# A change to a kernel

A Trainium2 kernel in raw Bass. Each change is traced through the code before it is run; then its result is given, and at the end why.

## The inputs

From the reference program:

~~~python
D_MODEL = 1024
BATCH = 1
SEQ = 256
DEPTH = 2
GRID_W = 64
CTX_LEN = 256
N_MIXERS = 4
EPS = 1e-6
ROPE_THETA = 10000.0
Q_BLOCK = 128
FNET_GROUPS = 8
FNET_GROUP_DIM = D_MODEL // FNET_GROUPS
DIFF_HEAD_DIM = 64
DIFF_HEADS = D_MODEL // (2 * DIFF_HEAD_DIM)
HGRN_EXPAND = 128
HGRN_HEADS = D_MODEL // HGRN_EXPAND
HGRN_HEAD_V = D_MODEL // HGRN_HEADS
HGRN_FORGET_DIM = HGRN_HEADS * HGRN_EXPAND
HGRN_CHUNK = 64
GQA_HEAD_DIM = 128
GQA_Q_HEADS = D_MODEL // GQA_HEAD_DIM
GQA_KV_HEADS = 2
GQA_GROUP = GQA_Q_HEADS // GQA_KV_HEADS
D_FF = -(-8 * D_MODEL // (3 * 256)) * 256
N_FNET_LAYERS = len(range(0, DEPTH, N_MIXERS))
N_DIFF_LAYERS = len(range(1, DEPTH, N_MIXERS))
N_HGRN_LAYERS = len(range(2, DEPTH, N_MIXERS))
N_GQA_LAYERS = len(range(3, DEPTH, N_MIXERS))
DEPTH_2 = 1
N_META = 16
MLA_HEADS = 8
MLA_NOPE = 128
MLA_ROPE = 64
MLA_V = 128
MLA_Q_RANK = 256
MLA_KV_RANK = 256
MLA_WIDTH = MLA_HEADS * MLA_V
ROPE_BASE = 10000.0
NA_HEADS = 16
NA_HEAD_DIM = 64
def setup_inputs(seed=0):
    out = dict(first_inputs(seed))
    for name, value in second_inputs(seed + 1).items():
        if name != "x":
            out[name + "_2"] = value
    return out
def setup_inputs(seed=0):
    import zlib
    import numpy as np
    out = dict(_drawn_inputs(seed))
    spreads = {}
    factors = {'fnet_b_out': 7.473,
     'diff_q_gain': 8.0,
     'diff_k_gain': 8.0,
     'diff_lambda': 2.975,
     'diff_subln_gain': 5.308,
     'norm_w_2': 5.962,
     'q_lat_norm_w_2': 8.0,
     'kv_lat_norm_w_2': 8.0,
     'mla_qn_w_2': 8.0,
     'mla_qpe_w_2': 8.0,
     'mla_kn_w_2': 8.0,
     'mla_kpe_w_2': 8.0,
     'na_q_norm_w_2': 8.0,
     'na_k_norm_w_2': 8.0,
     'na_meta_bias_2': 3.872}
    for name, (base, spread) in spreads.items():
        noise = np.random.default_rng([zlib.crc32(name.encode()), seed]).standard_normal(out[name].shape)
        drawn = base * np.exp(spread * noise) if base else spread * noise
        out[name] = jnp.asarray(drawn.astype(out[name].dtype))
    for name, factor in factors.items():
        out[name] = (out[name] * factor).astype(out[name].dtype)
    return out
~~~

## The kernel

This version passes the check below. Parts that the changes do not touch are left out, as marked.

~~~python
import math
from contextlib import ExitStack
import numpy as np
import concourse.bass as bass
from concourse import mybir
F32 = mybir.dt.float32
F32R = mybir.dt.float32r
ACT = mybir.ActivationFunctionType
ALU = mybir.AluOpType
AX_X = mybir.AxisListType.X
P = 128
D = 1024
KD = D // P
L = 256
# ... lines 15 to 24 left out
N_META = 16
# ... lines 26 to 30 left out
RAW_SLOTS = 4
SPLIT_SLOTS = 4
AHEAD = SPLIT_SLOTS
SLAB = 2048
# ... lines 35 to 43 left out
KEYS = (NEAR + N_META, 2 * N_META + NEAR)
KEYS_AT = (0, NEAR)
# ... lines 46 to 101 left out
    at, out = 0, {}
# ... lines 103 to 107 left out
G = slab_starts()
DQ_G = [G["diff_qv"] + 2 * s for s in range(4)]
DV_G = [G["diff_qv"] + 2 * s + 1 for s in range(4)]
NAV_G = [G["mix"] + 2 * s for s in range(3)] + [G["nav3"]]
# ... lines 112 to 122 left out
    _group.update(first=len(ADA_SLABS), pairs_before=sum(x["n"] for x in ADA_GROUPS[:_g]))
# ... lines 124 to 132 left out
def build(nc, d, out):
    with ExitStack() as ctx:
        def sb(name, shape, dt=F32):
            return ctx.enter_context(nc.sbuf_tensor(name, shape, dt))
        def sem(name):
            return ctx.enter_context(nc.semaphore(name))
        ps = ctx.enter_context(nc.psum_tensor("ps", [P, 8, 512], F32))
        x_lat = sb("x_lat", [P, KD, L])
        x_ctx = sb("x_ctx", [P, KD, LC])
        x_meta = sb("x_meta", [P, KD, N_META])
        HW = L2 + L
# ... lines 144 to 147 left out
        raw = sb("raw", [P, RAW_SLOTS, SLAB])
# ... lines 149 to 155 left out
        nrm = sb("nrm", [P, 2, HW])
        t1 = sb("t1", [P, L2])
# ... lines 158 to 181 left out
        T, at = {}, 0
# ... lines 183 to 185 left out
        def view(at, n, pattern=None, **kw):
# ... lines 187 to 233 left out
        x_ctx_flat = x_ctx[:].rearrange("p k n -> p (k n)")
# ... lines 235 to 237 left out
        wTs = x_ctx_flat[:, 2 * L:4 * L].rearrange("p (c n) -> p c n", c=2)
        wT2 = x_ctx_flat[:, 0:4 * L].rearrange("p (c j n) -> p c j n", c=2, j=2)
        wTm = x_ctx_flat[0:32 + N_META, 4 * L:5 * L]
        def nv_side(rows, at, n):
            if at < 512:
                return tab[rows, ROTARY_AT + at:ROTARY_AT + at + n]
            return x_ctx_flat[rows, 6 * L + at - 512:6 * L + at - 512 + n]
        def nv_of(t, at, n):
            if t < 2:
                return nv_real[:, t, at:at + n]
            return nv_side(slice(0, N_META), at, n)
# ... lines 249 to 255 left out
        def par_of(name, k=0, n=1):
            at = N_ADA + PAR_AT[name] + k
            return par[:, at:at + n]
# ... lines 259 to 272 left out
        landed = [sem(f"slab_landed_{i}") for i in range(RAW_SLOTS)]
# ... lines 274 to 290 left out
        v_ch = sem("dve_chain")
# ... lines 292 to 312 left out
        s_unit = sem("unit_done")
        s_usq = sem("unit_squared")
        s_usum = sem("unit_summed")
# ... lines 316 to 321 stand in the diff
        s_ex = sem("exp_done")
        s_lam = sem("lambda_applied")
# ... lines 324 to 349 left out
        def positive(eng, s, value):
            if type(value) is int and value <= 0:
                return
            eng.wait_ge(s, value)
        def raw_half(at):
            g, half = divmod(at, 2)
            v = raw[:, g % RAW_SLOTS, :]
# ... lines 357 to 377 left out
        def split_half(which, at):
            _, n, k = raw_half(at)
            v = which[:, at % SPLIT_SLOTS, 0:n]
            return v.rearrange("p (k n) -> p k n", k=k) if k > 1 else v
        def round_half(act, q, at):
            act.wait_ge(landed[at // 2 % RAW_SLOTS], 2 * (q - at) + 16 * (at // 2 // RAW_SLOTS + 1))
            positive(act, used, q - SPLIT_SLOTS + 1)
# ... lines 385 to 387 left out
        def split_low(dve, q, at):
            dve.wait_ge(rounded, q + 1)
            for v, place in half_parts(at):
                ins = nc.vector.tensor_tensor(place(wl), v, place(wh).bitcast(F32), ALU.subtract)
# ... lines 392 to 397 stand in the diff
            return which[:, at % SPLIT_SLOTS, 0:k * n].rearrange("p (k n) -> p k n", k=k)
        def product(o, w_hi, w_lo, m_hi, m_lo, first, last, **kw):
# ... lines 400 to 410 left out
        def mod_parts(layer, n, ctx_too):
            sec = 0 if n == 0 else 3
            parts = [(lambda k: x_lat[:, k, :], 0, L, lambda k: gsc[:, layer, n, k, 0:1],
                      lambda k: ada[:, layer, sec * KD + k, 0:1])]
            if ctx_too:
# ... lines 416 to 427 stand in the diff
                    ah, al),
        }
        BASE, SPLIT_BASE, at = {}, {}, 0
        at_s = 0
        for name, (tiles, *_rest) in NORMS.items():
            BASE[name], SPLIT_BASE[name] = at, at_s
            at += tiles
            at_s += tiles if _rest[2] is not None else 0
        ORDER = list(NORMS)
        SUMS = {"ffn0": [(5, 0, NT)], "diff": [(0, 0, NT)], "ffn1": [(7, 0, L)],
# ... lines 438 to 443 left out
        def norm_square(act, name, k):
            _, _, parts, _, _ = NORMS[name]
# ... lines 446 to 450 left out
            elif k >= 2:
                act.wait_ge(s_sum, b + k - 1)
            at = 0
            for src, _, w, _, _ in parts:
                ins = nc.scalar.activation(sq[:, k % 2, at:at + w], src(k), ACT.Square)
                at += w
            ins.then_inc(s_sq, 1)
        def norm_rstd(act, link, name):
            tiles, dim, parts, _, _ = NORMS[name]
            n = sum(p[2] for p in parts)
            act.wait_ge(s_sum, BASE[name] + tiles)
            for bank, a, b in SUMS[name]:
                ins = nc.scalar.activation(rstd[:, 1, a:b], ps[:, bank, 0:b - a], ACT.Ln, bias=eps_c[:, 0:1],
# ... lines 464 to 476 stand in the diff
        def norm_act(act, link, name):
            for k in range(NORMS[name][0]):
                norm_square(act, name, k)
            norm_rstd(act, link, name)
            if NORMS[name][3] is not None:
                norm_round(act, name)
        def norm_dve(dve, name):
            tiles, _, parts, hi, lo = NORMS[name]
            b, sb_ = BASE[name], SPLIT_BASE[name]
            dve.wait_ge(s_rstd, ORDER.index(name) + 1)
            positive(dve, s_h, b)
            def scaled(k):
                if k >= 2:
# ... lines 490 to 496 stand in the diff
                ins.then_inc(s_mul, 1)
            def shifted(k):
                dve.wait_ge(s_mul, b + k + 1)
# ... lines 500 to 507 stand in the diff
                        ins = nc.vector.scalar_tensor_tensor(
                            out=lo[:, k, off:off + w], in0=src, scalar=shift(k) if shift else 0.0,
                            in1=hi[:, k, off:off + w].bitcast(F32), op0=ALU.add, op1=ALU.subtract)
# ... lines 511 to 517 left out
        def squares_added(pool, name):
            n = sum(p[2] for p in NORMS[name][2])
            for k in range(1, N_ADDED):
                pool.wait_ge(s_sq, BASE[name] + k + 1)
                if k == 1:
                    positive(pool, s_sum, BASE[name])
# ... lines 524 to 526 left out
                nc.gpsimd.tensor_tensor(sq_acc[:, 0:n], first, sq[:, k % 2, 0:n], ALU.add).then_inc(s_added, 1)
        def norm_sum(pe, name, k):
            tiles, _, parts, _, _ = NORMS[name]
            if name in GATHERED and k < N_ADDED:
                if k == N_ADDED - 1:
                    pe.wait_ge(s_added, added_before(name, k))
                    bank, a, b = SUMS[name][0]
                    nc.tensor.matmul(ps[:, bank, 0:b - a], T["ones"], sq_acc[:, a:b], start=True, stop=False)\
# ... lines 535 to 537 left out
            for bank, a, b in SUMS[name]:
                ins = nc.tensor.matmul(ps[:, bank, 0:b - a], T["ones"], sq[:, k % 2, a:b], start=(k == 0),
# ... lines 540 to 544 left out
        def unit(kind, q, k, col, cols, width, frees, **kw):
            return dict(kind=kind, q=q, k=k, col=col, cols=cols, w=width, frees=frees, **kw)
        def seg(dst, a, b):
            return (dst, a, b)
        DIFF_UNITS, LAT_UNITS, GATE_UNITS, MLA_UNITS, NA_GATE_UNITS, NA_UNITS = [], [], [], [], [], []
        for h in range(8):
            DIFF_UNITS.append(unit("head", 2 * G["diff_k"] + h, KD, 0, P, NT, 1,
                                   red="half", dim=64, gain="dk", rope=("cos_d", "sin_d", L),
                                   out=[seg(dk[:, h, L:NT], L, NT)], dst=dk[:, h, 0:L]))
        for s in range(4):
            for h in (2 * s, 2 * s + 1):
                DIFF_UNITS.append(unit("head", 2 * DQ_G[s] + h % 2, KD, 0, P, L, 1,
                                       red="half", dim=64, gain="dq", rope=("cos_d", "sin_d", L), out=[],
                                       dst=dq[:, h, :]))
            for t in range(4):
                DIFF_UNITS.append(unit("token", 2 * DV_G[s] + 1, KD, 0, 256, P, 2 * (t == 3), tok=t * P,
                                       dst=dv[:, t, s * 256:(s + 1) * 256]))
        LAT_UNITS.append(unit("head", 2 * G["kpe"] + 1, KD, 0, P, L2, 2, red="half", dim=64,
                              gain="kpe", rope=("cos_m", "sin_m", L2), out=[],
                              dst=[(slice(0, 64), slice(0, L2), kp[0:64, :]),
                                   (slice(64, P), slice(0, L), kp[64:P, N_META:L2]),
                                   (slice(64, P), slice(L, L2), kp[64:P, 0:N_META])]))
        for m in range(2):
            LAT_UNITS.append(unit("copy", 2 * G["lat"] + m, KD, 0, P, L, 1, dst=lat32[:, m, 0:L]))
        for m in range(2):
            LAT_UNITS.append(unit("copy", 2 * G["lat"] + 2 + m, KD, 0, P, L2, 1, dst=lat32[:, m, L:HW]))
        hd = MLA_NOPE + MLA_ROPE
        def query_units(f):
            q = 2 * UQ_G[f // 2] + f % 2
            return [unit("head", q, 2, j * MLA_NOPE, P, L, 0, red="ones", dim=128, gain="qn", rope=None,
                         out=[seg(qn[:, 2 * f + j, :], 0, L)], src=0) for j in range(2)] + \
                   [unit("head", q, 2, 2 * MLA_NOPE, P, L, 1, red="half", dim=64, gain="qpe",
                         rope=("cos_m", "sin_m", L), out=[], dst=qp[:, f, :], src=0)]
        def key_value_units(h2):
            q = 2 * UKV_G[h2 // 2] + h2 % 2
            keys = [unit("head", q, 2, j * 256, P, L2, 0, red="ones", dim=128, gain="kn", rope=None,
                         out=[seg(kn[:, 2 * h2 + j, :], 0, L2)] if j == 0 else
                         [seg(kn[:, 2 * h2 + j, 0:N_META], L, L2), seg(kn[:, 2 * h2 + j, N_META:L2], 0, L)],
                         src=L) for j in range(2)]
            values = [unit("token", q, 2, None, 256, P if t < 2 else N_META, int(t == 2), tok=L + t * P, src=L,
                           dst=mv[:, t, h2 * 256:(h2 + 1) * 256] if t < 2 else
# ... lines 586 to 593 stand in the diff
            second, third = na_v[s][1:]
            ahead = [na_v[s + 1][0]] if s < 2 else []
            if s < 2:
# ... lines 597 to 604 left out
        for m in range(8):
            GATE_UNITS.append(unit("silu", 2 * G["gmla"] + m, KD, 0, P, L, 1, dst=mg[:, m, :]))
        for m in range(8):
            NA_UNITS.append(unit("head", 2 * G["naq"] + m, KD, 0, P, L, 1, red="half",
                                 dim=64, gain="naq", rope=None, out=[seg(nq[:, m, :], 0, L)]))
        for m in range(8):
            NA_UNITS.append(unit("head", 2 * G["nak"] + m, KD, 0, P, L2, 1, red="half",
# ... lines 612 to 624 stand in the diff
                n_unit += 1
                n_mid += not u["frees"]
                u["mid"] = n_mid
                if u["kind"] == "head":
                    u["h"] = n_head
                    n_head += 1
# ... lines 631 to 640 stand in the diff
            for i, u in enumerate(phase):
                u["bank"] = u.get("bank", banks[i % len(banks)])
                u["lag"] = 2 if phase is MLA_UNITS else 1
                u["prev"] = last_in.get(u["bank"])
                last_in[u["bank"]] = u
        ROPED = [u for u in ALL_UNITS if u.get("rope")]
        def unit_out(u):
            bank = u["bank"]
            if u["kind"] == "token":
                return ps[0:u["w"], bank, 0:u["cols"]]
            return ps[0:u["cols"], bank, 0:u["w"]]
        def unit_done(eng, u):
            if u["frees"]:
                eng.wait_ge(used, u["q"] + 1)
            else:
                eng.wait_ge(s_unit, u["mid"])
        def unit_start(pe, u, first_of_half):
            if first_of_half:
                pe.wait_ge(split, u["q"] + 1)
            v = u["prev"]
# ... lines 661 to 675 stand in the diff
                        return tile_of(w, q, 2, 512)[:, k, :].rearrange("p (h two e) -> p h two e", h=2,
                                                                        two=2)[:, :, 1, :]
# ... lines 678 to 682 left out
                nc.tensor.matmul(oo, mh[:, k, tok], cols(wh), start=first, stop=False)
                nc.tensor.matmul(oo, mh[:, k, tok], cols(wl), start=False, stop=False)
                ins = nc.tensor.matmul(oo, ml[:, k, tok], cols(wh), start=False, stop=last)
            elif q == 2 * G["kpe"] + 1:
                at = q - 1 + k // 4
                m = slice(off, off + u["w"])
                ins = product(o, tile_of(wh, at, 4, P)[:, k % 4, :], tile_of(wl, at, 4, P)[:, k % 4, :],
                              mh[:, k, m], ml[:, k, m], first, last)
            else:
# ... lines 692 to 694 left out
                m = slice(off, off + u["w"])
# ... lines 696 to 701 left out
        def units_pe(pe, phase, h_base=None, before=0):
            lag = phase[0]["lag"]
            for i in range(len(phase) + lag):
                if i == 0 and h_base is not None:
                    for u in phase[:2]:
                        unit_start(pe, u, True)
                    for k in range(KD):
                        pe.wait_ge(s_h, h_base + k + 1)
                        for u in phase[:2]:
                            unit_tile(u, k)
                elif before <= i < len(phase) and (i > 1 or h_base is None):
                    unit_start(pe, phase[i], i == 0 or phase[i - 1]["q"] != phase[i]["q"])
                    for k in range(phase[i]["k"]):
                        unit_tile(phase[i], k)
                if i >= lag and phase[i - lag]["kind"] == "head":
                    u = phase[i - lag]
                    h, m = u["h"], u["cols"]
                    pe.wait_ge(s_usq, h + 1)
                    positive(pe, s_urs, h - 1)
                    nc.tensor.matmul(ps[0:m, 3 + h % 2, 0:u["w"]], T[u["red"]][0:m, 0:m],
                                     sq[0:m, h % 2, 0:u["w"]], start=True, stop=True).then_inc(s_usum, 1)
        def halves_after(phase, i):
            halves = []
            if 1 <= i <= len(phase) and phase[i - 1]["frees"] == 2:
                halves.append(phase[i - 1]["q"])
            if i < len(phase) and phase[i]["frees"]:
                halves.append(phase[i]["q"] + 1 - phase[i]["frees"])
            return halves
        def units_act(act, link, phase, halves=True):
            lag = phase[0]["lag"]
            for i in range(len(phase) + lag):
                if i < len(phase):
                    u = phase[i]
                    unit_done(act, u)
                    if u["kind"] == "head":
# ... lines 737 to 743 stand in the diff
                                ins = nc.scalar.activation(place, unit_out(u)[:, c * P:(c + 1) * P], f)
                        else:
                            ins = nc.scalar.activation(u["dst"], unit_out(u), f)
                        ins.then_inc(s_ucp, 1)
                if i >= lag and phase[i - lag]["kind"] == "head":
                    u = phase[i - lag]
                    m, w = u["cols"], u["w"]
                    act.wait_ge(s_usum, u["h"] + 1)
                    positive(act, s_unrm, u["h"] - 1)
                    inverse = rstd[0:m, u["h"] % 2, 0:w]
                    link(nc.scalar.activation(inverse, ps[0:m, 3 + u["h"] % 2, 0:w], ACT.Ln,
                                              bias=eps_c[0:m, 0:1], scale=1.0 / u["dim"]))
# ... lines 756 to 761 stand in the diff
                if i >= lag and phase[i - lag]["kind"] == "head":
                    u = phase[i - lag]
                    m = u["cols"]
                    o = unit_out(u)
                    dve.wait_ge(s_urs, u["h"] + 1)
                    outs = list(u["out"])
                    if u["rope"]:
# ... lines 769 to 772 left out
                        outs.append((nrm[0:m, u["h"] % 2, 0:w], 0, w))
                    for dst, a, b in outs:
                        ins = nc.vector.scalar_tensor_tensor(
                            out=dst, in0=o[:, a:b], scalar=par_of(u["gain"])[0:m, :], in1=rstd[0:m, u["h"] % 2, a:b],
                            op0=ALU.mult, op1=ALU.mult)
                    ins.then_inc(s_unrm, 1)
                if i >= lag and phase[i - lag].get("rope"):
                    u = phase[i - lag]
# ... lines 781 to 783 left out
                    positive(dve, s_urdy, u["r"])
                    tile = nrm[0:m, u["h"] % 2, 0:w]
                    places = u["dst"] if type(u["dst"]) is list else [(slice(0, m), slice(0, w), u["dst"])]
# ... lines 787 to 789 left out
                        mark(nc.vector.tensor_tensor(turned[to], tile[at], T[sin][at, 0:w], ALU.mult))
                    link(nc.vector.tensor_tensor(t1[0:m, 0:w], tile, T[cos][0:m, 0:w], ALU.mult))
# ... lines 792 to 797 stand in the diff
            if done:
                dve.wait_ge(s_urdy, done[-1]["r"] + 1)
# ... lines 800 to 826 left out
        def att_pe(pe, a, tail, last_unit):
            for i in range(a["steps"] + 6):
# ... lines 829 to 840 left out
                if i % 2 == 1 and 0 <= (i - 5) // 2 < a["heads"]:
# ... lines 842 to 844 left out
                    if h == 0:
                        pe.wait_ge(s_ucp, 16)
                    if h % a["pair"] == 0:
                        positive(pe, s_on, a["g0"] + f - 1)
                    part = P // a["pair"]
                    row = h % a["pair"] * part
                    plan = chunk_plan(a["keys"])
                    for j, (_, n) in enumerate(plan):
                        ins = nc.tensor.matmul(o_psum(a, f)[row:row + part, :], values_of(a, h, j, n),
# ... lines 854 to 857 left out
                if 2 <= i < a["steps"] + 2:
                    j0 = i - 2
                    pe.wait_ge(s_w, a["s0"] + j0 + 1)
                    if j0 == 1:
                        pe.wait_ge(s_ucp, 16)
                    positive(pe, s_trc, a["s0"] + j0 - 1)
# ... lines 864 to 873 left out
        def att_act(act, link, a, last_unit):
            diff = a["name"] == "diff"
            for i in range(a["steps"] + 10):
# ... lines 877 to 880 left out
                if i < a["steps"]:
                    for c in range(a["maps"]):
                        act.wait_ge(s_mx, a["s0"] + i + 1)
                        src = ps[:, score_bank(a, i, c), 0:a["keys"]]
# ... lines 885 to 934 left out
        def att_dve(dve, link, mark, a, last_unit):
# ... lines 936 to 940 left out
            def weights(i, inverted):
                j = i % deep
                dve.wait_ge(v_ch, inverted)
                if diff:
# ... lines 945 to 949 left out
                    nc.vector.scalar_tensor_tensor(out=exp[:, j, 0, 0:n], in0=exp[:, j, 1, 0:n],
                                                   scalar=rc[:, j, 1:2], in1=exp[:, j, 0, 0:n],
                                                   op0=ALU.mult, op1=ALU.add).then_inc(s_w, 1)
# ... lines 953 to 1058 left out
        def mla_dve(dve, link, mark):
            for r in range(3):
                link(nc.vector.memset(exm[:, r, L2:PAIR], 0.0))
            for i in range(MLA_STEPS + 6):
# ... lines 1063 to 1074 left out
                if i % 2 == 1 and 0 <= (i - 5) // 2 < 4:
                    f = (i - 5) // 2
                    dve.wait_ge(s_pv, MLA_H0 + f + 1)
                    positive(dve, s_os, MLA_G0 + f - 1)
# ... lines 1079 to 1087 left out
        PART_AT, parts = {}, [(g, k) for g in range(4) for k in range(4)]
        for i, n in zip(range(4, 16), (1, 2, 1, 2, 1, 1, 1, 2, 1, 2, 1, 1)):
            PART_AT[i], parts = parts[:n], parts[n:]
        assert not parts
        ROUND_AT = {2: [-2], 3: [-1], 13: [0], 14: [1], 15: [2], 16: [3]}
        def latent_part(pe, g, k):
# ... lines 1094 to 1108 left out
            elif k == 3:
                ins.then_inc(s_fill, 1)
        def latent_added(dve, g):
# ... lines 1112 to 1116 left out
            nc.vector.tensor_tensor(tile, ps[:, 7, :], tile, ALU.add).then_inc(s_part, 1)
        def na_pe(pe, tail):
            pe.wait_ge(s_gap, 1)
            for i in range(NA_STEPS + 4):
                if i == 2:
                    units_pe(pe, NA_UNITS[-1:])
# ... lines 1123 to 1131 left out
                if 2 <= i < NA_STEPS + 2:
                    j0 = i - 2
# ... lines 1134 to 1140 stand in the diff
                        nc.tensor.transpose(ps[:, 4 + j0 % 2, c * P:(c + 1) * P],
                                            ex3[:, j0 % 3, c, main:main + P], T["ident"])
# ... lines 1143 to 1147 left out
                    latent_part(pe, g, k)
                if i % 2 == 0 and 0 <= (i - 4) // 2 < 8:
# ... lines 1150 to 1155 stand in the diff
                    for c in range(2):
                        nc.tensor.matmul(ps[64 * c:64 * c + 64, 6, 0:L], nv_side(slice(0, 112), head[c].start, NA_DIM),
# ... lines 1158 to 1165 left out
        def na_act(act, link):
            for i in range(NA_STEPS + 5):
                if i == 2:
                    units_act(act, link, NA_UNITS[-1:], False)
# ... lines 1170 to 1193 left out
        def na_dve(dve, link, mark):
            nc.vector.memset(wTs[0:112, :, :], 0.0).then_inc(s_sides, 1)
            dve.wait_ge(s_gap, 2)
            for i in range(NA_STEPS + 6):
# ... lines 1198 to 1200 left out
                if i < NA_STEPS:
                    f, t = divmod(i, 2)
                    n, off = KEYS[t], KEYS_AT[t]
# ... lines 1204 to 1206 left out
                    for c in range(2):
                        if t == 0:
                            dve.wait_ge(s_bias, 2 * f + c + 1)
                        nc.vector.tensor_tensor_reduce(
                            out=ex3[:, i % 3, c, 0:n], in0=ps[:, (i % 2) * 2 + c, 0:n],
                            in1=bias[:, (2 * f + c) % 4, off:off + n], scale=-1.0, scalar=3.0e38,
                            op0=ALU.add, op1=ALU.min, accum_out=nm[:, i % 3, c:c + 1]).then_inc(s_mx, 1)
                if 1 <= i <= NA_STEPS:
                    j = i - 1
                    n = KEYS[j % 2]
                    dve.wait_ge(s_ex, NA_M0 + 2 * (j + 1))
                    dve.wait_ge(v_ch, mark(nc.vector.reciprocal(rc[:, j % 3, 0:2], sm[:, j % 3, 0:2])))
# ... lines 1219 to 1224 stand in the diff
                    if f >= 2:
                        dve.wait_ge(s_os, NA_G0 + f - 1)
                    nc.vector.tensor_tensor(nrm[:, f % 2, 0:L], ps[:, 6, 0:L], ng[:, f, :],
# ... lines 1228 to 1264 left out
        def _(sp):
            def load(g, src, k, n):
                load_slab(sp, g, g, src, k, n)
            sp.dma_start(rows[0:N_PAR, P:2 * P], d["params"]).then_inc(s_rows, 16)
            sp.dma_start(tab[:, 0:FIRST], d["tables"][:, 0:FIRST]).then_inc(s_rows, 16)
            sp.dma_start(rows[0:N_ADA, 0:P], d["b_ada"]).then_inc(s_rows, 16)
            for a, src in enumerate((d["x"], d["ctx"])):
                sp.dma_start(xin[:, 2 * a:2 * a + 2, :], src[0].rearrange("(t p) n -> p t n", p=P))\
                    .then_inc(s_xin[a], 16)
            sp.dma_start(meta_in[0:N_META, :], d["meta_tokens_2"]).then_inc(s_xin[2], 16)
            sp.dma_start(big[:, TRIG_AT:TRIG_AT + FOURIER], d["fourier"]).then_inc(s_four, 16)
            def ada_load(i):
# ... lines 1277 to 1279 left out
                if before:
                    sp.wait_ge(s_adau, before[-1] + 1)
                elif slab["slot"] in ("x0", "x1"):
                    sp.wait_ge(s_f1, KD)
                elif slab["slot"] in ("ab0", "ab1", "tables"):
                    sp.wait_ge(s_f2, KD)
                elif slab["slot"] == "free":
                    sp.wait_ge(s_turn, 1)
                layer, block = divmod(group["at"] + slab["p"] * group["step"], 6 * KD)
                sp.dma_start(ada_slot(slab["slot"]),
# ... lines 1290 to 1297 left out
            for s in range(2):
                sp.wait_ge(s_adau, s + 1)
                fnet_load(s)
            ada_loads(4, 10)
            for s in (2, 3):
                sp.wait_ge(s_adau, 4 + s + 1)
# ... lines 1304 to 1331 left out
            def ffn1(i, t, at):
                for j in range(2):
                    load_slab(sp, G["ffn1_in"] + 2 * t + j, at + j,
                              d["ffn_w_in"][1, :, bass.ds(t * 256 + j * D_FF, 256)], KD, 256)
            ffn1(0, 0, G["ffn1_in"])
            with sp.Fori(0, 5) as i:
# ... lines 1338 to 1346 left out
            def na_value_load(s):
                load(NAV_G[s], w_in[0, :, IN_NAV + s * 256:IN_NAV + (s + 1) * 256], KD, 256)
# ... lines 1349 to 1361 left out
            sp.wait_ge(s_fov, 2)
# ... lines 1363 to 1365 left out
            sp.dma_start(rows_of(0, 0, D), big[:, 0:D]).then_inc(s_out, 16)
            for c in range(2):
                sp.wait_ge(s_fov, 3 + c)
                sp.dma_start(rows_of(1, c * 512, 512), big[:, D + c * 512:D + (c + 1) * 512])\
                    .then_inc(s_out, 16)
            sp.wait_ge(s_out, 48)
        @block.gpsimd
        def _(pool):
# ... lines 1374 to 1376 left out
            def late_both(i, layer, col):
                for j in range(4):
                    if type(i) is int and i == 0:
# ... lines 1380 to 1384 left out
            def late_one(i):
                for j in range(4):
                    for v in range(2):
                        buf = (2 * j + v) % 4
                        if type(i) is int and i == 0 and j < 2:
# ... lines 1390 to 1396 left out
            pool.dma_start(meta_b[:, :], bass.AP(tensor=d["meta_bias"].tensor, offset=0,
                                                 ap=[[0, P], [1, NA_HEADS * N_META]])).then_inc(s_metab, 16)
# ... lines 1399 to 1407 left out
            def side_values(at, n):
                pool.dma_start(nv_side(slice(32, 64), at, n), nv_real[96:P, 0, at:at + n]).then_inc(s_side, 16)
# ... lines 1410 to 1416 stand in the diff
            nc.gpsimd.memset(nkx[:, :, NEAR + N_META:NEAR + 2 * N_META], 0.0).then_inc(s_gap, 1)
            nc.gpsimd.memset(bias[:, :, NEAR + N_META:NEAR + 2 * N_META], MASKED).then_inc(s_gap, 1)
# ... lines 1419 to 1426 left out
            for h in range(NA_HEADS):
                s = h % 4
# ... lines 1429 to 1435 stand in the diff
                    at = RUNS_AT + (NA_HEADS - 1 - h) * RUN + REL_C * (ROWS - 1) + NEAR_C - 1 + t * SHIFT_C
                    run = bass.AP(tensor=big, offset=at, ap=[[13824, P], [-1, NEAR_C], [-REL_C, ROWS]])
                    mask = bass.AP(tensor=tab, offset=sum(list(TABLE_COLS.values())[:N_KEPT - 1]) + t * NEAR_C,
                                   ap=[[KEPT, P], [1, NEAR_C], [0, ROWS]])
                    to = t * (NEAR + 2 * N_META)
                    ins = nc.gpsimd.tensor_tensor(bias[:, s, to:to + NEAR].rearrange("p (c r) -> p c r", r=ROWS),
                                                  run, mask, ALU.add)
                ins.then_inc(s_bias, 1)
        @block.scalar
        def _(act):
            def link(ins):
                a_count[0] += 1
                ins.then_inc(a_ch, 1)
                act.wait_ge(a_ch, a_count[0])
# ... lines 1450 to 1453 left out
            link(nc.scalar.activation(cond[:, :], par_of("c", 0, 2 * KD), ACT.Silu))
# ... lines 1455 to 1470 left out
            for part in range(2):
                c = slice(part * 512, (part + 1) * 512)
# ... lines 1473 to 1496 left out
            for m, q in enumerate(FNET_OUT_Q):
# ... lines 1498 to 1500 left out
                nc.scalar.activation(ex[:, m % 2, 0, :], ps[:, m % 4, :], ACT.Identity, scale=1.0,
                                     bias=par_of("fnet_b", m)).then_inc(s_opa, 1)
# ... lines 1503 to 1509 left out
            def silu_gate(i, j, n, gtile, q):
                act.wait_ge(used, q + 1)
                positive(act, s_act, gtile + 2 * i + j - 1)
                nc.scalar.activation(nrm[:, j, 0:n], ps[:, j, 0:n], ACT.Silu).then_inc(s_silu, 1)
# ... lines 1514 to 1588 left out
            act.wait_ge(s_ucp, LAT_UNITS[-1]["c"] + 1)
# ... lines 1590 to 1605 left out
        def _(dve):
            def link(ins):
                v_count[0] += 1
                ins.then_inc(v_ch, 1)
                dve.wait_ge(v_ch, v_count[0])
# ... lines 1611 to 1634 left out
            def ada_group_out(gi):
# ... lines 1636 to 1638 left out
                nc.vector.tensor_tensor(
# ... lines 1640 to 1642 left out
                    ALU.add).then_inc(s_adav, n)
# ... lines 1644 to 1646 left out
            def late_out():
# ... lines 1648 to 1656 left out
                nc.vector.tensor_tensor(
# ... lines 1658 to 1660 left out
                    ALU.add).then_inc(s_adav, LATE_BOTH + 2 * LATE_ONE)
# ... lines 1662 to 1671 left out
            def add_halves(part):
                c = slice(part * 512, (part + 1) * 512)
                for a in range(2):
                    dve.wait_ge(s_second, 2 * part + a + 1)
# ... lines 1676 to 1678 left out
                    dve.wait_ge(s_halves, 4 * part + 2 * a + 1)
                    nc.vector.scalar_tensor_tensor(out=half_sum[a][:, c], in0=first, scalar=r, in1=half_sum[a][:, c],
                                                   op0=ALU.mult, op1=ALU.add).then_inc(s_halves, 1)
# ... lines 1682 to 1693 left out
            def inner_scaled(g):
# ... lines 1695 to 1702 left out
                nc.vector.scalar_tensor_tensor(out=first, in0=ada[:, 0, g:g + 2, :], scalar=math.sqrt(L / P),
                                               in1=first, op0=ALU.mult, op1=ALU.add).then_inc(s_f1s, 2)
            def outer_split(g):
# ... lines 1706 to 1714 left out
                nc.vector.tensor_tensor(m[:, :, L - 1:P:-1], cos[:, :, 1:P], sin, ALU.add).then_inc(s_f2d, 1)
# ... lines 1716 to 1904 left out
            for b in range(4):
# ... lines 1906 to 1911 left out
                nc.vector.tensor_tensor(big[:, b * 512:(b + 1) * 512], ps[:, b, :],
                                        x_tok[:, b // 2, b % 2 * 512:(b % 2 + 1) * 512], ALU.add).then_inc(s_fov, 1)
        @block.tensor
        def _(pe):
# ... lines 1916 to 2133 left out
            def ffn0_turn(i, at, h_base=None, between=None):
                first = i * 4 + q
                positive(pe, s_silu, i * 2)
                half_ffn(first, at, NT, 0, h_base, between)
                positive(pe, s_act, i * 2)
                half_ffn(first + 2, at + 2, NT, 2, between=(lambda: ada_turn(4)) if h_base is not None else None)
# ... lines 2140 to 2157 left out
            pe.wait_ge(s_ucp, 14)
# ... lines 2159 to 2171 left out
            def ffn1_turn(i, at, h_base=None):
                first = i * 4 + q1
                positive(pe, s_silu, i * 2 + KF)
                half_ffn(first, at, L, 0, h_base)
                positive(pe, s_act, i * 2 + KF)
# ... lines 2177 to 2196 left out
            pe.wait_ge(s_xta, 1)
            units_pe(pe, MLA_UNITS)
# ... lines 2199 to 2204 stand in the diff
                    u = NA_GATE_UNITS[i - MLA_STEPS]
                    unit_start(pe, u, True)
# ... lines 2207 to 2210 left out
            units_pe(pe, NA_UNITS[:-1])
            pe.wait_ge(s_unrm, max(u["h"] for u in NA_UNITS if u["kind"] == "head") + 1)
            pe.wait_ge(s_ucp, NA_GATE_UNITS[-1]["c"] + 1)
# ... lines 2214 to 2241 left out
def kernel(**inputs):
# ... lines 2243 to 2259 left out
    arrays = {
        "tables": kept, "fourier": fourier, "params": params, "b_ada": flat("b_ada", N_ADA, P),
        "meta_bias": flat("na_meta_bias_2", NA_HEADS * N_META),
# ... lines 2263 to 2269 left out
    d = {n[3:]: nc.dram_tensor(n, a.shape, mybir.dt.from_np(a.dtype), kind="ExternalInput").ap()
         for n, a in arrays.items()}
    out = nc.dram_tensor("out_0", (1, L, D), F32, kind="ExternalOutput").ap()
# ... lines 2273 to 2275 left out
~~~

## The check

Each version is built for the chip and then run in the instruction-level simulator with its race detector on. The run must end, and the outputs must be finite and agree with the reference within bounds. A version can fail by a data race, a semaphore race, a deadlock, NaN or inf, wrong values, a read of memory that it has not written, or a refusal by the build. The simulator fills memory that was never written with NaN and refuses most reads of bytes that still belong to an earlier tile.

## Change 1, to the kernel above

~~~diff
--- before.py
+++ after.py
@@ -316,6 +316,7 @@
         s_urs = sem("unit_rstd")
         s_unrm = sem("unit_normed")
         s_ucp = sem("unit_copied")
+        s_meta = sem("meta_values_summed")
         s_urdy = sem("unit_ready")
         s_sc = sem("scores_done")
         s_mx = sem("row_max")
@@ -392,6 +393,9 @@
             ins.then_inc(split, 1)
         def load_slab(sp, g, at, src, k, n):
             positive(sp, split, 2 * (g - RAW_SLOTS + 1))
+            for u in META_UNITS:
+                if type(g) is int and u["q"] // 2 == g - RAW_SLOTS:
+                    unit_done(sp, u)
             sp.dma_start(raw[:, at % RAW_SLOTS, 0:k * n].rearrange("p (k n) -> p k n", k=k),
                          src.rearrange("(k p) n -> p k n", p=P)).then_inc(landed[at % RAW_SLOTS], 16)
         def tile_of(which, at, k, n):
@@ -416,12 +420,14 @@
                 parts.append((lambda k: x_ctx[:, k, :], L, LC, lambda k: gsc[:, layer, n, k, 1:2],
                               lambda k: ada[:, layer, sec * KD + k, 1:2]))
             return parts
+        def meta_of(k):
+            return x_meta[:, k, :]
         NORMS = {
             "ffn0": (KD, D, mod_parts(0, 1, True), hh, hl),
             "diff": (KD, D, mod_parts(1, 0, True), hh, hl),
             "ffn1": (KD, D, mod_parts(1, 1, False), hh, hl),
             "second": (KD, D, [(lambda k: x_lat[:, k, :], 0, L, lambda k: par_of("norm_w", k), None),
-                               (lambda k: x_meta[:, k, :], L, N_META, lambda k: par_of("norm_w", k), None)],
+                               (meta_of, L, N_META, lambda k: par_of("norm_w", k), None)],
                        hh, hl),
             "lat": (2, MLA_RANK, [(lambda k: lat32[:, k, 0:L], 0, L, lambda k: par_of("q_lat", k), None),
                                   (lambda k: lat32[:, k, L:HW], L, L2, lambda k: par_of("kv_lat", k), None)],
@@ -464,13 +470,15 @@
                                            scale=1.0 / dim)
             link(ins)
             nc.scalar.activation(rstd[:, 0, 0:n], rstd[:, 1, 0:n], ACT.Exp, scale=-0.5).then_inc(s_rstd, 1)
+        def norm_place(src, k, at, w):
+            return src(k) if src is meta_of else nrm[:, k % 2, at:at + w]
         def norm_round(act, name):
             tiles, _, parts, hi, _ = NORMS[name]
             for k in range(tiles):
                 act.wait_ge(s_mul, BASE[name] + k + 1)
                 at = 0
-                for _, off, w, _, shift in parts:
-                    ins = nc.scalar.activation(hi[:, k, off:off + w], nrm[:, k % 2, at:at + w], ACT.Identity,
+                for src, off, w, _, shift in parts:
+                    ins = nc.scalar.activation(hi[:, k, off:off + w], norm_place(src, k, at, w), ACT.Identity,
                                                bias=shift(k) if shift else 0.0)
                     at += w
                 ins.then_inc(s_hh, 1)
@@ -490,7 +498,7 @@
                     dve.wait_ge(s_h, b + k - 1)
                 at = 0
                 for src, _, w, scale, _ in parts:
-                    ins = nc.vector.scalar_tensor_tensor(out=nrm[:, k % 2, at:at + w], in0=src(k),
+                    ins = nc.vector.scalar_tensor_tensor(out=norm_place(src, k, at, w), in0=src(k),
                                                          scalar=scale(k), in1=rstd[:, 0, at:at + w],
                                                          op0=ALU.mult, op1=ALU.mult)
                     at += w
@@ -500,8 +508,8 @@
                 if hi is not None:
                     dve.wait_ge(s_hh, sb_ + k + 1)
                 at = 0
-                for _, off, w, _, shift in parts:
-                    src = nrm[:, k % 2, at:at + w]
+                for part, off, w, _, shift in parts:
+                    src = norm_place(part, k, at, w)
                     if hi is None:
                         ins = nc.vector.tensor_scalar(h32[:, k, off:off + w], src, shift(k), None, ALU.add)
                     else:
@@ -586,8 +594,8 @@
                            [mv[32 * c:32 * c + N_META, 2, (2 * h2 + c) * P:(2 * h2 + c + 1) * P] for c in range(2)]) for t in range(3)]
             return keys + values
         def na_value_units(s):
-            return [unit("token", 2 * NAV_G[s] + 1, KD, 0, 256, P if t < 2 else N_META, 2 * (t == 2), tok=t * P,
-                         dst=nv_of(t, s * 256, 256)) for t in range(3)]
+            return [unit("token" if t < 2 else "meta", 2 * NAV_G[s] + 1, KD, 0, 256, P if t < 2 else N_META,
+                         2 * (t == (1 if s < 3 else 2)), tok=t * P, dst=nv_of(t, s * 256, 256)) for t in range(3)]
         na_v = [na_value_units(s) for s in range(4)]
         MLA_UNITS.append(na_v[0][0])
         for s in range(4):
@@ -612,13 +620,13 @@
                                  dim=64, gain="nak", rope=None,
                                  out=[seg(nkx[:, m, NEAR:NEAR + N_META], L, L2), seg(nkx[:, m, 0:NEAR], 0, NEAR),
                                       seg(nkx[:, m, NEAR + 2 * N_META:], L - NEAR, L)]))
-        for u, bank in zip(na_v[3], (5, 6, 5)):
+        for u, bank in zip(na_v[3], (6, 5, 6)):
             NA_UNITS.append(dict(u, bank=bank))
         for m in range(8):
             NA_GATE_UNITS.append(unit("silu", 2 * G["gna"] + m, KD, 0, P, L, 1, dst=ng[:, m, :]))
         DIFF_UNITS[-2]["bank"], DIFF_UNITS[-1]["bank"] = 6, 5
         PHASES = [DIFF_UNITS, LAT_UNITS, GATE_UNITS, MLA_UNITS, NA_GATE_UNITS, NA_UNITS]
-        n_unit = n_head = n_rope = n_copy = n_mid = 0
+        n_unit = n_head = n_rope = n_copy = n_mid = n_meta = 0
         for phase in PHASES:
             for u in phase:
                 u["u"] = n_unit
@@ -631,10 +639,14 @@
                     if u["rope"]:
                         u["r"] = n_rope
                         n_rope += 1
+                elif u["kind"] == "meta":
+                    u["v"] = n_meta
+                    n_meta += 1
                 else:
                     u["c"] = n_copy
                     n_copy += 1
         ALL_UNITS = [u for phase in PHASES for u in phase]
+        META_UNITS = [u for u in ALL_UNITS if u["kind"] == "meta"]
         last_in = {}
         for phase in PHASES:
             banks = (0, 1, 2, 5, 6, 7) if phase is MLA_UNITS else (0, 1, 2)
@@ -661,15 +673,20 @@
             if v:
                 if v["kind"] == "head":
                     pe.wait_ge(s_unrm, v["h"] + 1)
+                elif v["kind"] == "meta":
+                    pe.wait_ge(s_meta, v["v"] + 1)
                 else:
                     pe.wait_ge(s_ucp, v["c"] + 1)
         def unit_tile(u, k):
             mh, ml = (ah, al) if "src" in u else (hh, hl)
             off = u.get("src", 0)
-            o = unit_out(u)
             q = u["q"]
             first, last = k == 0, k == u["k"] - 1
-            if u["kind"] == "token":
+            o = unit_out(u) if u["kind"] != "meta" else None
+            if u["kind"] == "meta":
+                ins = nc.tensor.matmul(ps[32 * (k % 4):32 * (k % 4) + N_META, u["bank"], 0:256], x_meta[:, k, :],
+                                       raw[:, q // 2 % RAW_SLOTS, k * 256:(k + 1) * 256], start=(k < 4), stop=(k >= 4))
+            elif u["kind"] == "token":
                 tok = slice(u["tok"], u["tok"] + u["w"])
                 if u["col"] is None:
                     def cols(w):
@@ -737,7 +754,7 @@
                         positive(act, s_usum, u["h"] - 1)
                         nc.scalar.activation(sq[0:u["cols"], u["h"] % 2, 0:u["w"]], unit_out(u),
                                              ACT.Square).then_inc(s_usq, 1)
-                    else:
+                    elif u["kind"] != "meta":
                         f = ACT.Silu if u["kind"] == "silu" else ACT.Copy
                         if type(u["dst"]) is list:
                             for c, place in enumerate(u["dst"]):
@@ -756,6 +773,15 @@
                     nc.scalar.activation(inverse, inverse, ACT.Exp, scale=-0.5).then_inc(s_urs, 1)
                 for q in halves_after(phase, i) if halves else ():
                     round_next(act, q)
+        def meta_summed(dve, link, u):
+            unit_done(dve, u)
+            part = [ps[32 * j:32 * j + N_META, u["bank"], 0:256] for j in range(4)]
+            so_far = [x_ctx_flat[32 * j:32 * j + N_META, 5 * L:6 * L] for j in range(4)]
+            positive(dve, s_meta, u["v"])
+            link(nc.vector.tensor_copy(so_far[1], part[0]))
+            for j in (1, 2):
+                link(nc.vector.tensor_tensor(so_far[j + 1], part[j], so_far[j], ALU.add))
+            nc.vector.tensor_tensor(u["dst"], part[3], so_far[3], ALU.add).then_inc(s_meta, 1)
         def units_dve(dve, link, mark, phase):
             lag = phase[0]["lag"]
             for i in range(len(phase) + lag):
@@ -792,6 +818,8 @@
                     for r, n, place in places:
                         ins = nc.vector.tensor_tensor(place, t1[r, n], turned[r, n], ALU.add)
                     ins.then_inc(s_urdy, 1)
+                if i < len(phase) and phase[i]["kind"] == "meta":
+                    meta_summed(dve, link, phase[i])
                 for q in halves_after(phase, i):
                     split_next(dve, q)
             done = [u for u in phase if u.get("rope")]
@@ -1134,7 +1162,7 @@
                     main, side, n = (0, P, 48) if j0 % 2 == 0 else (64, 0, 64)
                     pe.wait_ge(s_w, NA_S0 + j0 + 1)
                     if j0 == 1:
-                        pe.wait_ge(s_ucp, NA_UNITS[-1]["c"] + 1)
+                        pe.wait_ge(s_ucp, NA_UNITS[-2]["c"] + 1)
                     if j0 >= 2:
                         pe.wait_ge(s_trc, NA_S0 + j0 - 1)
                     for c in range(2):
@@ -1150,6 +1178,8 @@
                     f = (i - 4) // 2
                     pe.wait_ge(s_trc, NA_S0 + 2 * f + 2)
                     pe.wait_ge(s_side, 96 if f < 6 else 144)
+                    if f == 0:
+                        pe.wait_ge(s_meta, 4)
                     if f >= 1:
                         pe.wait_ge(s_on, NA_G0 + f)
                     head = [slice((2 * f + c) * NA_DIM, (2 * f + c + 1) * NA_DIM) for c in range(2)]
@@ -1219,6 +1249,8 @@
                     nc.vector.tensor_tensor(ex3[:, j % 3, :, 0:n], ex3[:, j % 3, :, 0:n],
                                             bass.AP(tensor=rc, offset=2 * (j % 3), ap=[[6, P], [1, 2], [0, n]]),
                                             ALU.mult).then_inc(s_w, 1)
+                if i == 2:
+                    meta_summed(dve, link, NA_UNITS[-1])
                 if i % 2 == 1 and 0 <= (i - 5) // 2 < 8:
                     f = (i - 5) // 2
                     dve.wait_ge(s_pv, NA_H0 + f + 1)
@@ -1410,7 +1442,8 @@
                 pool.dma_start(nv_side(slice(64, 96), at, n), nv_real[0:32, 1, at:at + n]).then_inc(s_side, 16)
                 pool.dma_start(nv_side(slice(96, 96 + N_META), at, n), nv_side(slice(0, N_META), at, n))\
                     .then_inc(s_side, 16)
-            pool.wait_ge(s_ucp, na_v[2][2]["c"] + 1)
+            pool.wait_ge(s_ucp, na_v[2][1]["c"] + 1)
+            pool.wait_ge(s_meta, 3)
             side_values(0, 512)
             side_values(512, 256)
             pool.wait_ge(s_on, ATT["mla"]["g0"] + ATT["mla"]["groups"])
@@ -1429,7 +1462,8 @@
                 if h >= 4 and h % 2 == 0:
                     pool.wait_ge(s_mx, na_max_done(h - 3))
                 if h == 8:
-                    pool.wait_ge(s_ucp, NA_UNITS[-1]["c"] + 1)
+                    pool.wait_ge(s_ucp, NA_UNITS[-2]["c"] + 1)
+                    pool.wait_ge(s_meta, 4)
                     side_values(768, 256)
                 nc.gpsimd.tensor_copy(bias[:, s, NEAR:NEAR + N_META], meta_b[:, h * N_META:(h + 1) * N_META])
                 for t in range(2):
@@ -2199,6 +2233,7 @@
             pe.wait_ge(s_urdy, ROPED[-1]["r"] + 1)
             pe.wait_ge(s_unrm, max(u["h"] for u in MLA_UNITS if u["kind"] == "head") + 1)
             pe.wait_ge(s_ucp, max(u["c"] for u in MLA_UNITS if "c" in u) + 1)
+            pe.wait_ge(s_meta, 3)
             def mla_tail(i):
                 if MLA_STEPS <= i < MLA_STEPS + 3:
                     pe.wait_ge(s_ex, MLA_M0 + 2 * MLA_STEPS)
~~~

### Trace

1. Hunks in order.
- `s_meta`: new semaphore.
- `load_slab`: SP also waits `unit_done` of any meta unit whose slab is `g - RAW_SLOTS`.
- `meta_of`, `norm_place`: the normed meta part of "second" goes in place into `x_meta` instead of `nrm`; three users change.
- `na_value_units`: t=2 becomes kind "meta"; for s<3 the free of 2 moves to t=1.
- NA value banks (5,6,5) become (6,5,6).
- Numbering: `n_meta`, `u["v"]`, `META_UNITS`.
- `unit_start`, `unit_tile`: wait on `s_meta`; eight fp32 matmuls from `x_meta` and `raw` into four quadrants of one bank.
- `units_act`: skips meta copies.
- `meta_summed` on VectorE: scratch `x_ctx_flat[..., 5L:6L]`, called from `units_dve` and at i == 2 of `na_dve`.
- Waits: `s_ucp` counts moved to `NA_UNITS[-2]` and `na_v[2][1]`, with `s_meta` 3 or 4 added in PE and Pool.

2. Slab reuse. The meta unit reads `raw[:, q // 2 % RAW_SLOTS, k * 256:(k + 1) * 256]`, with q = 2*NAV_G[s]+1, so q//2 = NAV_G[s], the slab loaded by `load(NAV_G[s], ..., KD, 256)` as p (k n). k=7 ends at 2048 = SLAB. Has it landed? `unit_start` or an earlier unit of the half waits `split` >= q+1; the split waits `rounded`, which waits `landed`. Can SP overwrite too early? The old wait is on `split` only, and PE now reads raw itself. For g = NAV_G[s]+4 the new loop calls `unit_done(sp, u)`: s<3 has frees 0, so `s_unit >= mid`; s=3 has frees 2, so `used >= q+1`. Both come from the unit's last matmul (the increment lines are left out), and TensorE matmuls complete in program order, as the Trainium skill's TensorE page states. Closed for integer g.

3. Does moving the free harm the halves? For s<3 the t=1 token releases q-1 and q; the meta unit after it uses neither `wh` nor `wl`, only raw and `x_meta`. So ACT may round into those split slots while meta runs. `used` is a counter, so frees must come in q order. The assembling lines of MLA_UNITS (597 to 604) are left out, so any smaller q freed between second and third cannot be seen. The printed `second, third` and `ahead = [na_v[s + 1][0]]` put the next slab's first token after this group's start, which is consistent with q order. Nothing printed contradicts it.

4. In-place norm. `scaled(k)` now writes `x_meta[:, k, :]` from itself on VectorE, same elements, same offset. Do the squares still read the old data? `norm_rstd` waits `s_sum` for all tiles before `s_rstd`, and VectorE waits `s_rstd`, so every ACT square of x_meta is done. `norm_round` reads `norm_place(src, k, at, w)` after `s_mul`, and `shifted` reads after `s_mul` and `s_hh`. `src is meta_of` is identity on one function, and only "second" has it. The `rstd[:, 0, at:at + w]` offset is untouched. PE reads x_meta in the MLA phase, past the `s_h` waits of the latent projections. No later use of raw x_meta is printed.

5. Matmul arithmetic. k=0..3 with start=True at partitions 0, 32, 64, 96; k=4..7 accumulate into the same quadrants with start=False. Would the second start clear the first group's bits? The PSUM page says a first matmul clears bank × quadrants written; M=16 touches one quadrant, so the four are independent. K=128 uses the whole row span, so there is no row-tile conflict. Output starts at 0/32/64/96 are the column positions the TensorE page names. Both operands are fp32 and N=256 is within a bank. Partials: quadrant j holds k=j and k=j+4; the sum of four is the full product.

6. `meta_summed`. copy: PSUM rows 0..15 to SBUF rows 32..47. j=1: PSUM 32 + SBUF 32 to rows 64; j=2: PSUM 64 + SBUF 64 to rows 96; last: PSUM 96 + SBUF 96 to `u["dst"]` rows 0..15. Each add has one PSUM input and inputs starting in the same quadrant. Each read-after-write has a `link` between. Next call's overwrite of so_far[1]: its reader was linked; so_far[3] is guarded by `positive(dve, s_meta, u["v"])`. Values v = 0,1,2 in MLA and 3 in NA match execution order.

7. Scratch columns 5L:6L of x_ctx = 1280..1535. `wT2` ends at 4L, `wTm` at 5L, `nv_side` begins at 6L. x_ctx's own last readers are the first program's norms, finished earlier. Lines 235 to 237 and 249 to 255 are left out and could alias it; the printed views do not.

8. VectorE against PE in MLA. At trip i VectorE handles head i-2 first in program order, then waits for unit i. PE emits unit i's tiles before the sum matmul of i-2: does VectorE's head i-2 starve PE? Unit i needs only its bank's previous user, six units back, and a split made several halves ahead. SP's load of slab g+4 waits for a meta unit that is earlier in PE order. No cycle shows.

9. PSUM banks. A successor in the bank waits `s_meta >= v+1`. The matmuls after MLA wait `s_meta` 3. In NA: tokens in banks 6, 5, meta in 6, `prev` = token t=0, waited through `s_ucp`. Transposes at i=2 use bank 4; at i=3 (j0=1) bank 5, waiting `NA_UNITS[-2]["c"] + 1`, the t=1 token. Output in bank 6 starts at i=4, f=0, waiting `s_meta` 4. VectorE's sum at i=2 therefore finishes before that write.

10. Is the last meta summed twice? `na_dve` calls it once; if `units_dve` were called with all of NA_UNITS there would be a second. That call is left out. PE prints `units_pe(pe, NA_UNITS[:-1])` then `NA_UNITS[-1:]`, and `ROUND_AT = {2: [-2], 3: [-1]...}` supplies inside the NA loop the two halves that the last unit frees; a full-list call would produce those itself. So a `[:-1]` call is the consistent reading, though not proved.

11. NA progress. PE's last unit comes first in trip 2, before trip 2's scores, so VectorE's wait at i == 2 is met. Pool waits `s_meta` 4 at h == 8; VectorE at i = 2 needs heads 2 and 3 only. No cycle.

12. Values and counts. Pool's `side_values(0, 512)` and `(512, 256)` read nv rows: tokens by `s_ucp` of `na_v[2][1]`, meta rows by `s_meta` 3. The last 256 columns wait 4. The constants 14 and 16 on `s_ucp` concern DIFF copies, numbered before any meta unit. `max(... if "c" in u)` skips meta. Rotary columns in `tab` were ACT's target at the same point before; VectorE now writes them.

13. Weighing. No certain fault was met. The riskiest new access is PE's direct read of `raw`, closed by `unit_done(sp, u)` in `load_slab`. What remains open is in left-out lines: the unit order, the `units_dve` call, aliases of 5L:6L. The forecast is a pass.

Verdict before the run: it passes the check (chance of passing: 77 in 100).

### Result

The version passed the check. It also gave the right result on a Trainium2 chip.

## Why change 1 passed

A near version failed with a data race:

~~~text
RaceCondition: Single-core race (core 0)
WRITE(t1) without proper synchronization with prior op READ(t1) which is DVE instruction #945, but this WRITE is only synchronized with DVE instructions through #944.
Prior Instruction I-5181 : DVE TensorTensor wait:S[dve_chain]>=154 out=[dt.float32@big_set+2304:[[13824, 128], [1, 256]]] in=[dt.float32@t1_set:[[272, 128], [1, 256]], dt.float32@big_set+2304:[[13824, 128], [1, 256]]] op=AluOpType.add  update:S[unit_ready]++1
Current Instruction I-5189 : DVE TensorCopy wait:S[unit_done]>=22 out=[dt.float32@t1_set+8704:[[272, 16], [1, 256]]] in=[dt.float32@ps_set+512:[[4096, 16], [1, 256]]]  update:S[dve_chain]++1
~~~

From that version to this one:

~~~diff
--- before.py
+++ after.py
@@ -777,5 +777,6 @@
             unit_done(dve, u)
             part = [ps[32 * j:32 * j + N_META, u["bank"], 0:256] for j in range(4)]
-            so_far = [t1[32 * j:32 * j + N_META, 0:256] for j in range(4)]
+            so_far = [x_ctx_flat[32 * j:32 * j + N_META, 5 * L:6 * L] for j in range(4)]
+            positive(dve, s_meta, u["v"])
             link(nc.vector.tensor_copy(so_far[1], part[0]))
             for j in (1, 2):
~~~

The place most easily broken is the scratch of `meta_summed`. In the near version `so_far` lay in `t1`, which the rope code also uses. There `link(nc.vector.tensor_tensor(t1[0:m, 0:w], tile, T[cos][0:m, 0:w], ALU.mult))` is chained, but the add that reads `t1` only ends in `ins.then_inc(s_urdy, 1)`. The next rope head is held by `positive(dve, s_urdy, u["r"])`; `meta_summed` had no such wait.

The message names that pair. I-5181, a TensorTensor with `unit_ready` as its update, reads `t1`. I-5189, the TensorCopy, writes `t1`; its own wait is `unit_done>=22`, and the message states that it is synchronized only through #944, not #945. That program order on VectorE does not count as synchronization is the message's rule.

The passing version puts `so_far` in `x_ctx_flat[..., 5 * L:6 * L]`. The other printed views of `x_ctx_flat` avoid it: `wT2` ends at 4L, `wTm` at 5L, and `nv_side` starts at 6L. Between calls, the unchained reader is the last add, reading `so_far[3]`. It increments `s_meta`, and the next call waits `positive(dve, s_meta, u["v"])`. Scratch in `x_ctx_flat` without that wait was not run.

The trace in hindsight. The forecast was right. Steps 6 and 7 decided it: links and the `s_meta` wait order the scratch, and columns 1280 to 1535 are clear of the other printed views of `x_ctx_flat`.

Step 8 is false in "six units back": this fails for the first MLA units. `last_in` carries over phases, so without preset banks MLA unit 0 (bank 0) follows GATE unit 6 and unit 1 follows GATE unit 7, each two units back. The conclusion survives, since both GATE units are `silu` copies, whose branch in `units_act` waits for no head.

Steps 3, 7 and 10 rested on left-out lines: the MLA order, possible aliases of 5L:6L, and a guessed `[:-1]` call. The pass shows that none of them breaks this check.

To carry over. When a new multi-step sum borrows scratch on VectorE, list every other reader and writer of those bytes, those on the same engine included, and find the wait (or, on the same engine, an explicit drain) that covers the last, unchained one, both from other code and from the sum's own previous call.
